# A change to a kernel

A Trainium2 kernel in Tile. Each change is traced through the code before it is run; then its result is given, and at the end why.

## The reference

~~~python
import math
import jax, jax.numpy as jnp
from jax import lax
import numpy as np
D_MODEL = 1024
BATCH = 1
SEQ = 1024
DEPTH = 1
CHUNK = 64
D_MIX = D_MODEL
POOL_W = D_MIX // 2
POOL_WINDOWS = (2, 4, 8, 16)
N_POOL = len(POOL_WINDOWS)
POOL_GROUP = POOL_W // N_POOL
ATT_W = D_MIX - POOL_W
N_HEADS = 8
HEAD_DIM = ATT_W // N_HEADS
LEFT_CHUNKS = 8
BAND = (LEFT_CHUNKS + 1) * CHUNK
MAX_REL = 128
N_REL = 2 * MAX_REL + 1
D_FF = 2816
CONV_K = 3
PLE_DIM = 256
IN_COLS = POOL_W + 3 * ATT_W
EPS = 1e-6
kernel_name = "hybrid_pool_chunkattn_convffn_ple"
def rmsnorm(x, g):
    xf = x.astype(jnp.float32)
    y = xf * lax.rsqrt(jnp.mean(xf * xf, axis=-1, keepdims=True) + EPS)
    return (y * g.astype(jnp.float32)).astype(x.dtype)
def pool_mixer(u, w, b, scale):
    B, S, _ = u.shape
    ug = u.reshape(B, S, N_POOL, POOL_GROUP).astype(jnp.float32)
    cs = jnp.cumsum(ug, axis=1)
    cs = jnp.concatenate([jnp.zeros_like(cs[:, :1]), cs], axis=1)
    t = jnp.arange(S)
    pooled = []
    for gi, win in enumerate(POOL_WINDOWS):
        start = jnp.maximum(t + 1 - win, 0)
        cnt = (t + 1 - start).astype(jnp.float32)
        s = cs[:, t + 1, gi] - cs[:, start, gi]
        pooled.append(s / cnt[None, :, None])
    y = (jnp.stack(pooled, axis=2) - ug).astype(u.dtype)
    y = jnp.einsum('bsgc,gcd->bsgd', y, w) + b.reshape(N_POOL, POOL_GROUP)
    return y.reshape(B, S, POOL_W) * scale
def _rel_index():
    i = np.arange(CHUNK)[:, None]
    j = np.arange(BAND)[None, :]
    dist = i + LEFT_CHUNKS * CHUNK - j
    return (np.clip(dist, -MAX_REL, MAX_REL) + MAX_REL).astype(np.int32)
def chunk_attention(q, k, v, rel_bias):
    B, S, H, Dh = q.shape
    nc = S // CHUNK
    pad = LEFT_CHUNKS * CHUNK
    kp = jnp.pad(k, ((0, 0), (pad, 0), (0, 0), (0, 0)))
    vp = jnp.pad(v, ((0, 0), (pad, 0), (0, 0), (0, 0)))
    bias = rel_bias.astype(jnp.float32)[:, _rel_index()]
    qc = q.reshape(B, nc, CHUNK, H, Dh).transpose(1, 0, 2, 3, 4)
    scale = 1.0 / math.sqrt(Dh)
    band_pos = jnp.arange(BAND)
    def one_chunk(args):
        c, qb = args
        kb = lax.dynamic_slice_in_dim(kp, c * CHUNK, BAND, axis=1)
        vb = lax.dynamic_slice_in_dim(vp, c * CHUNK, BAND, axis=1)
        s = jnp.einsum('bqhd,bkhd->bhqk', qb, kb).astype(jnp.float32) * scale + bias
        valid = band_pos + c * CHUNK >= pad
        s = jnp.where(valid[None, None, None, :], s, -jnp.inf)
        pr = jax.nn.softmax(s, axis=-1).astype(vb.dtype)
        return jnp.einsum('bhqk,bkhd->bqhd', pr, vb)
    out = lax.map(one_chunk, (jnp.arange(nc), qc))
    return out.transpose(1, 0, 2, 3, 4).reshape(B, S, H * Dh)
def causal_dwconv(h, w, b):
    S = h.shape[1]
    hp = jnp.pad(h, ((0, 0), (CONV_K - 1, 0), (0, 0)))
    y = hp[:, 0:S] * w[0]
    for kk in range(1, CONV_K):
        y = y + hp[:, kk:kk + S] * w[kk]
    return y + b
def setup_inputs(seed: int = 0) -> dict:
    key = jax.random.key(seed)
    ks = jax.random.split(key, 20)
    f32 = jnp.float32
    nrm = lambda k, shape, s: (jax.random.normal(k, shape, f32) * s).astype(f32)
    return {
        "x": nrm(ks[0], (BATCH, SEQ, D_MODEL), 1.0),
        "p": nrm(ks[1], (DEPTH, BATCH, SEQ, PLE_DIM), 1.0),
        "norm_mix_g": 1.0 + nrm(ks[2], (DEPTH, D_MODEL), 0.02),
        "w_in": nrm(ks[3], (DEPTH, D_MODEL, IN_COLS), D_MODEL ** -0.5),
        "pool_w": nrm(ks[4], (DEPTH, N_POOL, POOL_GROUP, POOL_GROUP), POOL_GROUP ** -0.5),
        "pool_b": nrm(ks[5], (DEPTH, POOL_W), 0.01),
        "pool_scale": 1.0 + nrm(ks[6], (DEPTH, POOL_W), 0.1),
        "rel_bias": nrm(ks[7], (DEPTH, N_HEADS, N_REL), 0.5),
        "w_out": nrm(ks[8], (DEPTH, D_MIX, D_MODEL), 0.5 * D_MIX ** -0.5),
        "norm_ffn_g": 1.0 + nrm(ks[9], (DEPTH, D_MODEL), 0.02),
        "w_up": nrm(ks[10], (DEPTH, D_MODEL, 2 * D_FF), D_MODEL ** -0.5),
        "conv_w": nrm(ks[11], (DEPTH, CONV_K, D_FF), CONV_K ** -0.5),
        "conv_b": nrm(ks[12], (DEPTH, D_FF), 0.01),
        "w_down": nrm(ks[13], (DEPTH, D_FF, D_MODEL), 0.5 * D_FF ** -0.5),
        "norm_ple_g": 1.0 + nrm(ks[14], (DEPTH, D_MODEL), 0.02),
        "w_ple_gate": nrm(ks[15], (DEPTH, D_MODEL, D_MODEL), D_MODEL ** -0.5),
        "b_ple_gate": nrm(ks[16], (DEPTH, D_MODEL), 0.01),
        "w_ple": nrm(ks[17], (DEPTH, PLE_DIM, D_MODEL), 0.5 * PLE_DIM ** -0.5),
        "final_g": 1.0 + nrm(ks[18], (D_MODEL,), 0.02),
    }
def reference(x, p, norm_mix_g, w_in, pool_w, pool_b, pool_scale, rel_bias, w_out,
              norm_ffn_g, w_up, conv_w, conv_b, w_down, norm_ple_g, w_ple_gate,
              b_ple_gate, w_ple, final_g):
    B, S, _ = x.shape
    h = x
    for i in range(DEPTH):
        hn = rmsnorm(h, norm_mix_g[i])
        z = hn @ w_in[i]
        u = z[..., :POOL_W]
        q, k, v = jnp.split(z[..., POOL_W:], 3, axis=-1)
        q = q.reshape(B, S, N_HEADS, HEAD_DIM)
        k = k.reshape(B, S, N_HEADS, HEAD_DIM)
        v = v.reshape(B, S, N_HEADS, HEAD_DIM)
        a = pool_mixer(u, pool_w[i], pool_b[i], pool_scale[i])
        o = chunk_attention(q, k, v, rel_bias[i])
        h = h + jnp.concatenate([a, o], axis=-1) @ w_out[i]
        hn = rmsnorm(h, norm_ffn_g[i])
        up = hn @ w_up[i]
        gt, val = up[..., :D_FF], up[..., D_FF:]
        gt = causal_dwconv(gt, conv_w[i], conv_b[i])
        h = h + (jax.nn.gelu(gt, approximate=False) * val) @ w_down[i]
        hn = rmsnorm(h, norm_ple_g[i])
        gate = jax.nn.sigmoid(hn @ w_ple_gate[i] + b_ple_gate[i])
        h = h + gate * (p[i] @ w_ple[i])
    return rmsnorm(h, final_g)
_drawn_inputs = setup_inputs
def setup_inputs(seed=0):
    import zlib
    import numpy as np
    out = dict(_drawn_inputs(seed))
    spreads = {}
    factors = {'norm_mix_g': 8.0,
     'pool_b': 42.288,
     'rel_bias': 3.711,
     'norm_ffn_g': 6.795,
     'conv_b': 39.396,
     'norm_ple_g': 64.0,
     'b_ple_gate': 64.0,
     'final_g': 8.423,
     'p': 2.801,
     'w_ple_gate': 4.211,
     'w_ple': 2.81}
    for name, (base, spread) in spreads.items():
        noise = np.random.default_rng([zlib.crc32(name.encode()), seed]).standard_normal(out[name].shape)
        drawn = base * np.exp(spread * noise) if base else spread * noise
        out[name] = __import__('jax').numpy.asarray(drawn.astype(out[name].dtype))
    for name, factor in factors.items():
        out[name] = (out[name] * factor).astype(out[name].dtype)
    return out
~~~

## The kernel

This version passes the check below. Parts that the changes do not touch are left out, as marked.

~~~python
import numpy as np
import concourse.bass as bass
import concourse.tile as tile
from concourse import mybir
F32 = mybir.dt.float32
F32R = mybir.dt.float32r
AF = mybir.ActivationFunctionType
ALU = mybir.AluOpType
P = 128
SEQ = 1024
D = 1024
KT = D // P
NTOK = SEQ // P
N_HEADS = 8
HD = 64
# ... lines 16 to 28 left out
C_PS = C_PB + 4
C_GF = C_PS + 4
C_GP = C_GF + KT
C_BG = C_GP + KT
C_GL = C_BG + KT
# ... lines 34 to 55 left out
AHEAD = 60
UNITS = [(c, ts) for c in range(N_HEADS // 2) for ts in [(0, 1)] + [(t,) for t in range(2, NTOK)]]
NU = len(UNITS)
PER = NU // (N_HEADS // 2)
# ... lines 60 to 66 left out
def block_at(k, t):
    t0, t1 = group_at(t)
    return t1 * t + k if t0 == 0 else 5 * (t - t0) + k - t + 4 - max(0, 4 - t0)
def trunk(tc, xT, pT, vecs, w_qk0, w_in, w_v, bias, counts, pool_w, w_out, w_up, w_down,
          w_gate, w_ple, out):
    nc = tc.nc
    act, dve, pe, pool, sp = nc.scalar, nc.vector, nc.tensor, nc.gpsimd, nc.sync
    with tc.tile_pool(name="sb", bufs=1) as sb, \
            tc.tile_pool(name="ps", bufs=1, space=bass.MemoryType.PSUM) as pp, \
# ... lines 76 to 92 stand in the diff
            return ap.bitcast(F32)
        def mm3(ps, ahi, alo, bhi, blo, first, last, more=False):
            pe.matmul(ps, ahi, bhi, start=first, stop=False, skip_group_check=more)
            pe.matmul(ps, ahi, blo, start=False, stop=False, skip_group_check=more)
            pe.matmul(ps, alo, bhi, start=False, stop=last, skip_group_check=more)
        def split(src, hi, lo, pinned=False):
            both = (act.activation(hi, src, AF.Copy),
                    dve.tensor_tensor(lo, src, rv(hi), ALU.subtract))
            if pinned:
                for i in both:
                    tc.keep_in_program_order(i)
        mhalf = small[:, 0:1]
        pool.memset(mhalf, -0.5)
        pool.memset(ident, 0.0)
        pool.affine_select(out=ident, in_=ident, compare_op=ALU.not_equal, fill=1.0, base=0,
                           pattern=[[-1, P]], channel_multiplier=1)
        act.activation(small[:, 1:2], mhalf, AF.Exp)
# ... lines 110 to 119 stand in the diff
                 + [r(120 + 4 * s + 2 * y, 512).rearrange("p (k c) -> p k c", k=4) for y in range(2)] for s in range(3)]
        PT = [r(132 + 14 * y, 3584).rearrange("p (b x q) -> p b x q", x=2, q=P) for y in range(2)]
        raw = [f(4 * s, 1024) for s in range(2)]
        rstd_bc = f(8, 1024)
        biasb = [f(b, 640) for b in (12, 14.5, 57.875)]
        Sb = [f(b, 640) for b in (17, 19.5)]
        o32 = f(22, 4096).rearrange("p (h t) -> p h t", h=4)
        qk32 = [f(38 + 4 * s, 1024) for s in range(2)]
# ... lines 128 to 138 left out
        def load(src, n=1024):
            t = raw[rawn[0] % 2][:, 0:n]
            rawn[0] += 1
            sp.dma_start(t, src)
# ... lines 143 to 147 left out
        def v_mm(t, k, ps, wv):
            ts_ = slice((t % 4) * P, (t % 4 + 1) * P)
            mm3(ps, XTH[t // 4][:, k, ts_], XTL[t // 4][:, k, ts_], wv[0][:, k], wv[1][:, k],
# ... lines 151 to 153 left out
        def start_mm(k):
            for h in range(2):
                for c in range(2):
                    mm3(PS[:, 2 * c + h], w0h[:, k, c * P:(c + 1) * P], w0l[:, k, c * P:(c + 1) * P],
                        XTH[h][:, k], XTL[h][:, k], k == 0, k == KT - 1)
# ... lines 159 to 163 left out
        dve.memset(rv(warm), 0.0)
# ... lines 165 to 167 left out
        def squared(k):
            act.activation(xraw[k], xraw[k], AF.Square)
            if k:
                dve.tensor_tensor(xraw[0], xraw[0], xraw[k], ALU.add)
        for k in range(KT):
            xs = xraw[k]
            for h in range(2):
                sp.dma_start(xs[:, h * 512:(h + 1) * 512], xT[k, :, h * 512:(h + 1) * 512])
                if k == 0 and h == 0:
                    act.dma_start(vec, vecs)
                if k % 2 and h:
                    sp.dma_start(wvraw[k // 2], w_v[0, :, (k - 1) * 256:(k + 1) * 256])
                if (k, h) in blocks:
                    ka, ke = blocks[k, h]
                    sp.dma_start(wq[:, ka:ke], w_qk0[:, ka * 256:ke * 256].rearrange("p (k c) -> p k c", c=256))
            g = vec[:, C_GMIX + k:C_GMIX + k + 1]
            for h in range(2):
                xk = xs[:, h * 512:(h + 1) * 512]
                act.activation(XTH[h][:, k], xk, AF.Copy, scale=g)
                dve.scalar_tensor_tensor(XTL[h][:, k], xk, g, rv(XTH[h][:, k]), ALU.mult, ALU.subtract)
                if h == 0:
                    split(wq[:, k], w0h[:, k], w0l[:, k])
            if k % 2:
                wv = wvraw[k // 2].rearrange("p (k c) -> p k c", k=2)
                split(wv, wv1[0][:, k - 1:k + 1], wv1[1][:, k - 1:k + 1])
# ... lines 193 to 199 left out
        sp.dma_start(cnt, counts)
        for t in range(NTOK):
            pe.matmul(PS[:, 7, t:t + 1], xraw[0][:, t * P:(t + 1) * P], ones, start=True, stop=True)
        dve.tensor_scalar(rstd_tok, PS[:, 7, 0:NTOK], 1.0 / D, EPS, ALU.mult, ALU.add)
        pool.tensor_tensor(rstd_tok, rstd_tok, mhalf.to_broadcast([P, NTOK]), ALU.pow)
        start_mm(KT - 1)
        start_v(KT - 1)
        def v_outs(t, half, ps):
# ... lines 208 to 214 stand in the diff
            for fn in v_outs(t, half, ps):
                fn()
        def qk_out(c, h, ps):
            hs = slice(h * 512, (h + 1) * 512)
            dve.tensor_tensor(qk32[c][:, hs], ps, rstd_bc[:, hs], ALU.mult)
        laid = set()
        pending, now, owed = [], [0.0], set()
        def push(t, *fns):
            for n, fn in enumerate(fns):
                pending.append((t + 0.8 * n, len(pending), fn))
        def flush():
# ... lines 226 to 228 left out
            for _, _, fn in todo:
                fn()
        def lay(c, x, h):
            z = slice(h * 512, (h + 1) * 512)
            def last(fn):
                fn()
                laid.add((c, x, h))
            src = qk32[x][:, z]
            if x:
                hi, lo = [a[:, z] for a in K[c % 2]]
                return [lambda: act.activation(hi, src, AF.Copy),
                        lambda: last(lambda: dve.tensor_tensor(lo, src, rv(hi), ALU.subtract))]
            hi, lo = [a[:, z] for a in Q]
            return [lambda: act.activation(hi, src, AF.Copy, scale=-0.125),
                    lambda: last(lambda: dve.scalar_tensor_tensor(lo, src, -0.125, rv(hi), ALU.mult, ALU.subtract))]
        later, tail = [], []
        def run_later(n):
            for fn in later[:n]:
                fn()
            del later[:n]
        def rstd_rows(h):
# ... lines 250 to 252 left out
            act.activation(rstd_bc[:, h * 512:(h + 1) * 512], PS[:, 7], AF.Copy)
# ... lines 254 to 260 left out
        for t in range(VT0, NTOK):
# ... lines 262 to 269 left out
        def load_bias(h):
            b = biasb[h % 3]
            sp.dma_start(b, bias[h])
            def turned():
# ... lines 274 to 277 left out
        def softmax(todo, valued):
            for i, (x, b, ps, S, s_) in enumerate(todo):
# ... lines 280 to 287 left out
                def scaled(x=x, S=S, s_=s_):
                    if x:
                        act.activation(S, S, AF.Copy, scale=s_[:, 2:3])
                    else:
                        dve.tensor_scalar(S, S, s_[:, 2:3], None, ALU.mult)
# ... lines 293 to 298 left out
        def scores(u):
            c, ts = UNITS[u]
            Kh, Kl = K[c % 2]
            todo = []
            for z, t in enumerate(ts):
# ... lines 304 to 313 left out
                for x in range(2):
                    p0 = places[x][0]
                    ps = PS[:, p0:p0 + 3:2, 0:wide] if nk > 3 else PS[:, p0, 0:n]
# ... lines 317 to 319 left out
        def probs_t(u):
            c, ts = UNITS[u]
            total = key_tiles(u)
            def place(x, m):
                n = 2 * m + x
                return (2, HD * n) if n < 8 else (6, 384 + HD * (n - 8))
            for x in range(2):
                for m in range(total):
                    bank, col = place(x, m)
                    for y in range(2):
                        pe.transpose(PS[:, bank + y, col:col + HD], Sb[x][halves[y], m * P:(m + 1) * P],
                                     ident[halves[y], halves[y]], tile_position=(HD * y, 0))
            todo, m = [], 0
            for t in ts:
                nk = min(t + 1, BANDT)
                b0 = block_at(t + 1 - nk, t)
                for a, b in ((0, min(nk, 4)), (4, nk)):
                    if b > a:
                        bank, col = place(0, m + a)
                        todo.append((b0 + a, b0 + b, bank, PS[:, bank:bank + 2, col:col + 2 * HD * (b - a)]))
                m += nk
            return todo
        def probs_out(todo, valued):
            for a, b, bank, ps in todo:
                src = ps.rearrange("p a (n q) -> p n a q", q=HD)
                hi, lo = [pt[:, a:b].rearrange("p k x (a q) -> p (k x) a q", a=2) for pt in PT]
                far = bank > 3
                push(3.5 if far else 0.0, lambda hi=hi, src=src: act.activation(hi, src, AF.Copy))
                push((3.55 if valued else 4.4) if far else 2.5 if valued else 3.7,
                     lambda lo=lo, src=src, hi=hi: dve.tensor_tensor(lo, src, rv(hi), ALU.subtract))
        credit, turns, valued = 0.0, [], [False]
        def values(u):
            nonlocal credit
            c_, ts = UNITS[u]
            if not is_last(u):
                return
            t0, t1 = group_at(ts[-1])
            n, by = t1 - t0, 4 if t0 else t1
            while c_ >= 2 and len(v_ready) < t1 or u < NU - 1 and at[0] < 2.3:
# ... lines 359 to 362 left out
            reach = {k: (max(t0, k), min(t1, k + BANDT)) for k in range(max(0, t0 - 4), t1)}
            wide = [k for k, (a, b) in reach.items() if b - a == n]
# ... lines 365 to 367 left out
            free = (bankn[0] + 1) % 2
            if n == 2:
                bank = free if u < NU - 1 else 5
                Os = [PS[:, bank, 256 * j:256 * j + 256] for j in range(2)]
            else:
                Os = [PS[:, bank, 0:n * P] for bank in (5, free)]
            todo = [(part, k) for part in range(2) for k in keys]
            for j in range(2):
# ... lines 376 to 382 stand in the diff
            for j in range(2):
                a = halves[j]
                dve.tensor_tensor(o32[a, c_, t0 * P:t1 * P], Os[j][a], otmp[a, 0:n * P], ALU.add)
        nw = [0]
        bankn = [0]
        at = [0]
        blocks_, ready = [8 + 1, 4 + 1, 8 + 2, 4 + 2, 8 + 3, None, 4 + 3, 2, 3, 0, 1], {}
        wvr, wv2, there = [], [], set()
        def slot(last=None):
            if last is not None:
                assert unit_at[0] >= NU - 1
                return [None] + [r((142, 156)[last] + 2 * y, 512).rearrange("p (k c) -> p k c", k=4) for y in range(2)]
            nw[0] += 1
            return wring[(nw[0] - 1) % 3]
        def split_later(parts, soon=False):
            t = now[0] - 0.3 if soon else max(5.2, now[0] + 0.4)
            for i, (name, src, hi, lo) in enumerate(parts):
                def low(name=name, src=src, hi=hi, lo=lo):
                    (pool if name[0] in (4 + 1, 8 + 2, 4 + 2, 8 + 3, 2) else dve).tensor_tensor(lo, src, rv(hi), ALU.subtract)
                    there.add(name)
                push(t + 0.7 * i * (not soon), lambda src=src, hi=hi: act.activation(hi, src, AF.Copy))
                push(t + (0.25 + 0.02 * i if soon else 0.8 + 0.7 * i), low)
        def v_weights(z):
            wv2.append([w[0] for w in (slot(), slot())] if z == 0 else [slot()[0], r(156, 1024).rearrange("p (k c) -> p k c", k=4)])
            split_later([(("v", z, k), wvr[z][:, k], wv2[z][0][:, k], wv2[z][1][:, k])
                         for k in (slice(0, 2), slice(2, 4))], z == 1)
        def v_load(z):
            wvr.append(load(w_v[1, :, z * 1024:(z + 1) * 1024]).rearrange("p (k c) -> p k c", k=4))
        def weights(ct, half):
            if (ct, half) in ready:
                return
            if half == 0:
                raws_[ct] = load(w_in[ct]).rearrange("p (k c) -> p k c", k=KT)
            _, hi, lo = slot(half if ct == blocks_[-1] else None)
            ready[ct, half] = hi, lo
            split_later([((ct, half), raws_[ct][:, 4 * half:4 * half + 4], hi, lo)], ct == 4 + 3)
        raws_ = {}
        def project(ct, evac, wait=None):
# ... lines 421 to 423 left out
            behind = blocks_[blocks_.index(ct) + 1] if ct != blocks_[-1] else ""
            for h in range(2):
                bankn[0] += 1
                bank = bankn[0] % 2
                if bank in owed:
                    flush()
                for k in range(KT):
# ... lines 431 to 434 left out
                    hi, lo = ready[ct, k // 4]
                    mm3(PS[:, bank], hi[:, k % 4], lo[:, k % 4], XTH[h][:, k], XTL[h][:, k], k == 0, k == KT - 1)
                    if (h, k) == ((1, 0) if behind == blocks_[-1] else (0, 2)) and behind != "":
                        v_load(0) if behind is None else weights(behind, 0)
# ... lines 439 to 444 left out
                if wait:
                    while not all((wait[0], x, h) in laid for x in wait[1]):
# ... lines 447 to 449 left out
        def project_v():
# ... lines 451 to 453 left out
            for t0 in range(0, NTOK, 2):
                bankn[0] += 1
                bank = bankn[0] % 2
# ... lines 457 to 461 left out
                for i, (t, z) in enumerate(order):
                    ps = PS[:, bank, 256 * (t % 2):256 * (t % 2) + 256]
# ... lines 464 to 473 left out
                for z in range(2):
                    t = t0 + z
                    hi, lo = v_outs(t, 1, PS[:, bank, 256 * z:256 * z + 256])
# ... lines 477 to 487 left out
        def project_u(g):
            def evac(h, ps):
                hs = slice(h * 512, (h + 1) * 512)
# ... lines 491 to 496 left out
            eng, queue = (pool, later) if g != 1 else (dve, tail)
# ... lines 498 to 521 left out
        def mix(g, between=None):
            yh, yl = ya[g]
            a32 = a32s[g % 2]
            for h in range(2):
                hs = slice(h * 512, (h + 1) * 512)
                ps = PS[:, 6 + h]
                gs = slice(g * P, (g + 1) * P)
                mm3(ps, pwh[:, gs], pwl[:, gs], yh[:, hs], yl[:, hs], True, True)
                act.activation(a32[:, hs], ps, AF.Identity, bias=pbs[:, g:g + 1],
                               scale=vec[:, C_PS + g:C_PS + g + 1])
            if between:
                between()
            for h in range(2):
                hs = slice(h * 512, (h + 1) * 512)
# ... lines 536 to 575 left out
        def unit(u):
# ... lines 577 to 579 left out
            if u < NU:
                c, ts = UNITS[u]
# ... lines 582 to 654 left out
        HS = [slice(0, 512), slice(512, 1024)]
        H = [f(8 + 4 * d, 1024) for d in range(KT)]
# ... lines 657 to 661 left out
        class Norm:
            def __init__(self, ts, acc, sq, ssq_bank, out_bank, whole=True):
                self.whole = whole
                self.ts, self.acc, self.sq, self.n = ts, acc, sq, 0
                self.nt = (ts.stop - ts.start) // P
                z = nst[0]
                self.ssq = PS[:, ssq_bank, 4 * z:4 * z + self.nt]
                self.out = PS[:, out_bank, 0:self.nt * P]
                self.s = stat[z % len(stat)][:, 0:self.nt]
                nst[0] += 1
            def add(self, d, eng=dve):
                src = H[d][:, self.ts]
                self.q = self.sq[self.n % len(self.sq)]
                if self.n == 0:
                    act.activation(self.acc, src, AF.Square)
                else:
                    act.activation(self.q, src, AF.Square)
                    if self.n < KT - 1 or self.whole:
                        eng.tensor_tensor(self.acc, self.acc, self.q, ALU.add)
                self.n += 1
            def sums(self):
                for t in range(self.nt):
                    ts_ = slice(t * P, (t + 1) * P)
                    pe.matmul(self.ssq[:, t:t + 1], self.acc[:, ts_], ones, start=True, stop=self.whole)
                    if not self.whole:
                        pe.matmul(self.ssq[:, t:t + 1], self.q[:, ts_], ones, start=False, stop=True)
                dve.tensor_scalar(self.s, self.ssq, 1.0 / D, EPS, ALU.mult, ALU.add)
                pool.tensor_tensor(self.s, self.s, mhalf.to_broadcast([P, self.nt]), ALU.pow)
            def rows(self, dst=None):
                for t in range(self.nt):
                    pe.transpose(self.out[:, t * P:(t + 1) * P], self.s[:, t:t + 1].to_broadcast([P, P]), ident)
                if dst is not None:
                    act.activation(dst, self.out, AF.Copy)
# ... lines 695 to 697 left out
        norm_a = Norm(HS[0], tmp[0], tmp[2:3], 6, 6)
        norm_b = Norm(HS[1], tmp[1], tmp[3:4], 6, 6, False)
# ... lines 700 to 704 left out
        v_pool = tc.tile_pool(name="v", bufs=1)
        V = v_pool.__enter__().tile([P, SEQ], F32, name="V")
# ... lines 707 to 743 left out
        def summed(to, a, b, op=ALU.add):
# ... lines 745 to 775 left out
        def product(bank, first):
            i = done[0]
            prepare(i + 1)
            form = forms[order[i][1]]
# ... lines 780 to 786 left out
        b11, b21, b12, b22 = hn[0][0:4], hn[0][4:8], hn[1][0:4], hn[1][4:8]
# ... lines 788 to 820 left out
        def keep(dst, bank, scale=1.0):
            with tc.high_priority(AHEAD):
                act.activation(dst, PS[:, bank], AF.Copy, scale=scale)
        def seed(to, bank, scale=1.0):
# ... lines 825 to 868 left out
        def values_in(ts, negative=None):
# ... lines 870 to 883 left out
        def store(dst, ts=slice(0, SEQ)):
# ... lines 885 to 898 left out
        def down_mm(d, h, bank, ws, gs):
            for i in range(2):
                w_, a = ws[i], gs[i]
                mm3(PS[:, bank], w_[0][:, d * P:(d + 1) * P], w_[1][:, d * P:(d + 1) * P],
                    a[:, h * 512:(h + 1) * 512], a[:, 1024 + h * 512:1024 + (h + 1) * 512], i == 0, i == 1)
        def down_add(d, h, bank):
            dve.tensor_tensor(H[d][:, HS[h]], H[d][:, HS[h]], PS[:, bank], ALU.add)
# ... lines 906 to 947 left out
        def ask():
            if not raws:
                return
            for side in "wa":
                for kind in ("one", "grow"):
                    queue = todo_of[side, kind]
                    while queue:
# ... lines 955 to 961 left out
                        grown = parts(side, g, n)[1]
# ... lines 963 to 981 left out
        def split_next(pinned=False):
# ... lines 983 to 993 left out
            for side in "wa":
                sign = -1.0 if side == "a" and n in NEGATIVE else 1.0
                for j in range(2):
                    t = raws[side, buffer(side, n), j]
                    hi, lo = pairs[side, j]
# ... lines 999 to 1007 left out
        def down_next():
# ... lines 1009 to 1012 left out
            for d in range(4):
                for j in range(2):
                    (whi, wlo), (ahi, alo) = pairs["w", j], pairs["a", j]
                    ds_ = slice(d * P, (d + 1) * P)
                    mm3(PS[:, 4 + d], whi[:, ds_], wlo[:, ds_], ahi, alo, fresh and j == 0, j == 1, not fresh)
                to, h = {1: (4, 1), 5: (4, 1), 6: (4, 1), 7: (4, 1), 2: (0, 0), 4: (4, 0), 3: (0, 1)}[n]
# ... lines 1019 to 1023 left out
        def downs(fi, at):
            return {n: [down_next] for i, n in enumerate(steps[fi]) if i in at}
        for fi in range(4):
            up(fi, negative(fi))
            if fi == 0:
                b_pool = tc.tile_pool(name="bq", bufs=1)
                bp = b_pool.__enter__()
# ... lines 1031 to 1033 left out
                for s, side in enumerate("wa"):
                    for j in range(2):
                        p_ = spots[2 * s + j]
                        pairs[side, j] = p_[:, 0:512], p_[:, 512:1024]
                        for q, kind in enumerate(("one", "grow")):
# ... lines 1039 to 1042 left out
            if fi == 2:
                for d in range(4):
                    for a, b, op in ((H[4 + d][:, HS[0]], H[4 + d][:, HS[1]], ALU.subtract),
                                     (H[d][:, HS[1]], H[4 + d][:, HS[1]], ALU.add)):
# ... lines 1047 to 1054 left out
        gv2 = [r(64 + 8 * s, 2048) for s in range(2)]
        wd2 = [(r(8 * s, 1024), r(8 * s + 4, 1024)) for s in range(2)]
        wp = [(r(44 + 8 * k, 1024), r(48 + 8 * k, 1024)) for k in range(2)]
        pt = [[(r(b, 512), r(b + 2, 512)) for b in (96 + 16 * h, 104 + 16 * h)] for h in range(2)]
        banks = (4, 5, 6, 7, 0, 2, 1, 3)
# ... lines 1060 to 1062 left out
        for k in range(2):
            pieces += [(w_ple[k, :, ts], wp[k][0][:, ts], wp[k][1][:, ts]) for ts in HS]
        for z, fi in enumerate(last_f):
            pieces += [(w_down[fi, :, ts], wd2[z][0][:, ts], wd2[z][1][:, ts]) for ts in HS]
        pieces += [(pT[k, :, HS[1]], *pt[1][k]) for k in range(2)]
        npiece = [0]
        def late_pairs(n):
            for _ in range(n):
                src, hi, lo = pieces[npiece[0]]
                t = late[npiece[0]]
                npiece[0] += 1
                with tc.issue_after(newest[0].ins):
                    sp.dma_start(t, src)
                split(t, hi, lo, True)
        up(last_f[0], None, downs(last_f[0], (3, 5)))
        hooks = downs(last_f[1], (0, 2, 4, 6))
        hooks.setdefault(1, []).insert(0, lambda: store(gv2[0]))
        for n, many in ((6, 2), (7, 4), (4, 6)):
# ... lines 1081 to 1158 stand in the diff
        def emit(norm):
            n = 1024 // (norm.nt * P)
            for d in range(0, KT, n):
                h_ = HH[:, d:d + n, norm.ts]
# ... lines 1163 to 1231 stand in the diff
                o, ps = outs[t][:, zs], PS[:, turned[t][z]]
                if t:
                    dve.tensor_scalar(o, ps, norm.s[:, t:t + 1], None, ALU.mult)
# ... lines 1235 to 1242 stand in the diff
    w_in = i["w_in"][0]
    w_up = i["w_up"][0]
    d = {}
    d["xT"] = c(x.T).reshape(KT, P, SEQ)
    d["pT"] = c(i["p"][0, 0].T).reshape(2, P, SEQ)
    def cols(v, n):
        return np.asarray(v).reshape(n, P).T
    cw = i["conv_w"][0]
    d["vecs"] = c(np.concatenate(
        [cols(i["norm_mix_g"][0], KT)] + [cols(cw[j], NF) for j in range(3)]
        + [cols(i["conv_b"][0], NF), cols(i["pool_b"][0], 4), cols(i["pool_scale"][0], 4)]
        + [cols(i[n], KT) for n in ("norm_ffn_g", "norm_ple_g", "b_ple_gate", "final_g")], axis=1))
    wt = w_in.reshape(KT, P, 16, P).transpose(2, 1, 0, 3)
    d["w_qk0"] = c(np.concatenate([wt[4], wt[8]], axis=2)).reshape(P, KT * 2 * P)
    d["w_in"] = c(wt[:12]).reshape(12, P, D)
    d["w_v"] = c(w_in[:, 1536:].reshape(KT, P, 2, 256).transpose(2, 1, 0, 3)).reshape(2, P, KT * 256)
    ii = np.arange(P)[:, None] + 512 - np.arange(BANDT * P)[None, :]
    d["bias"] = c(i["rel_bias"][0][:, np.clip(ii, -MAX_REL, MAX_REL) + MAX_REL])
    d["counts"] = np.tile((1.0 / np.arange(1, 17)).astype(np.float32)[None, :], (P, 1))
    d["pool_w"] = c(i["pool_w"][0].transpose(1, 0, 2)).reshape(P, 512)
# ... lines 1263 to 1269 stand in the diff
    import concourse.bacc as bacc
    from concourse.bass_utils import run_bass_kernel_spmd
    data = _layout({k: np.asarray(v) for k, v in inputs.items()})
    nc = bacc.Bacc("TRN2", target_bir_lowering=False, num_devices=1, dynamic_dma_scratch_size=1024)
    arrays, args = {}, []
    for name, a in data.items():
        arrays[f"in_{name}"] = a
        args.append(nc.dram_tensor(f"in_{name}", a.shape, mybir.dt.from_np(a.dtype), kind="ExternalInput").ap())
    out = nc.dram_tensor("out_h", (D * SEQ,), F32, kind="ExternalOutput").ap()
    with tile.TileContext(nc) as tc:
        trunk(tc, *args, out)
    r = run_bass_kernel_spmd(nc, [arrays], core_ids=[0])
    o = r.results[0]["out_h"]
    return np.concatenate([o[:D * 768].reshape(D, 768).T, o[D * 768:].reshape(256, D)]).reshape(1, SEQ, D)
~~~

## The check

Each version is built for the chip and then run in the instruction-level simulator with its race detector on. The run must end, and the outputs must be finite and agree with the reference within bounds. A version can fail by a data race, a semaphore race, a deadlock, NaN or inf, wrong values, a read of memory that it has not written, or a refusal by the build. The simulator fills memory that was never written with NaN and refuses most reads of bytes that still belong to an earlier tile. Tile gives a tile its slot at its first write; tiles of one tag take their slots in the order in which the code first writes them, while other ready work may be reordered; a deadlock over slots is found when the kernel is built. The race detector takes semaphore waits and drains, with what follows from them, as order. Queue order serves between TensorE's matmuls and transposes, except in the row-tile case below; on another engine it does not order a compute instruction's write after an earlier compute instruction's read, whatever the distance. It also counts as data races, when nothing orders them, two engines on one PSUM bank and 32-partition quadrant, reads included; two matmuls from different row tiles of one tiling mode into one bank and quadrant; and two Pool instructions in which different Q7 cores both read or both write the same 16 partitions, the cores being counted from each operand's start partition. A wait on an engine's compute instruction covers its earlier compute instructions. Most reads of SBUF or PSUM bytes last written under another tensor's name are refused, padding included.

## Change 1, to the kernel above

~~~diff
--- before.py
+++ after.py
@@ -76,17 +76,21 @@
             tc.manual_schedule(engines={mybir.EngineType.PE}):
         vec = sb.tile([P, NVEC], F32, name="vec")
         small = sb.tile([P, 88], F32, name="small")
-        R = sb.tile([P, 32768], F32R, name="R")
+        R = sb.tile([P, 24576], F32R, name="R")
         F = sb.tile([P, 15488], F32, name="F")
         ident = sb.tile([P, P], F32, name="ident")
         PS = pp.tile([P, 8, 512], F32, name="PS")
+        r_pool = tc.tile_pool(name="r2", bufs=1)
+        R2 = r_pool.__enter__().tile([P, 8192], F32R, name="R2")
         b_pool = tc.tile_pool(name="b1", bufs=1)
         B = b_pool.__enter__().tile([P, 8192], F32R, name="B")
         KW = 256
         def r(kb, n):
             if kb >= 128:
                 return B[:, int((kb - 128) * KW):int((kb - 128) * KW) + n]
-            return R[:, int(kb * KW):int(kb * KW) + n]
+            to, kb = ((R, kb) if kb < 16 else (R2, kb - 16) if kb < 32 else (R, kb - 16) if kb < 80 else
+                      (R2, kb - 64) if kb < 96 else (R, kb - 32))
+            return to[:, int(kb * KW):int(kb * KW) + n]
         def f(kb, n):
             return F[:, int(kb * KW):int(kb * KW) + n]
         def rv(ap):
@@ -110,10 +114,8 @@
         rstd_tok = small[:, 8:16]
         st = [small[:, b:b + 3] for b in (24, 27, 30, 33, 56, 59, 62, 66)]
         cnt = small[:, 40:56]
-        xh = [r(32 * h, 8192) for h in range(2)]
-        XTH = [a[:, 0:4096].rearrange("p (k t) -> p k t", k=KT) for a in xh]
-        XTL = [a[:, 4096:8192].rearrange("p (k t) -> p k t", k=KT) for a in xh]
-        V = r(64, 8192).rearrange("p (k h c) -> p k h c", k=NTOK, h=N_HEADS)
+        XTH, XTL = [[r(32 * h + 16 * y, 4096).rearrange("p (k t) -> p k t", k=KT) for h in range(2)] for y in range(2)]
+        V = [r(64 + 4 * t, 1024).rearrange("p (h c) -> p h c", h=N_HEADS) for t in range(NTOK)]
         Q = [r(96 + 4 * x, 1024) for x in range(2)]
         K = [[r(104 + 8 * s + 4 * x, 1024) for x in range(2)] for s in range(2)]
         wring = [[r(120 + 4 * s, 1024).rearrange("p (k c) -> p k c", k=4)]
@@ -208,7 +210,7 @@
             s = rstd_tok[:, t:t + 1]
             pv = ps.rearrange("p (h c) -> p h c", h=4)
             hs = slice(4 * half, 4 * half + 4)
-            hi, lo = V[:, t, hs, 0:HD], V[:, t, hs, HD:2 * HD]
+            hi, lo = V[t][:, hs, 0:HD], V[t][:, hs, HD:2 * HD]
             return (lambda: act.activation(hi, pv, AF.Copy, scale=s),
                     lambda: dve.scalar_tensor_tensor(lo, pv, s, rv(hi), ALU.mult, ALU.subtract))
         def v_out(t, half, ps):
@@ -376,7 +378,7 @@
                 for n_, (part, k) in enumerate(todo):
                     a, b = reach[k]
                     b0 = block_at(k, a)
-                    pe.matmul(Os[j][:, (a - t0) * P:(b - t0) * P].rearrange("p (t q) -> p t q", q=P), V[:, k, 2 * c_ + j],
+                    pe.matmul(Os[j][:, (a - t0) * P:(b - t0) * P].rearrange("p (t q) -> p t q", q=P), V[k][:, 2 * c_ + j],
                               PT[part][:, b0:b0 + by * (b - a - 1) + 1:by, j], start=n_ == 0, stop=n_ == len(todo) - 1)
             for j in range(2):
                 act.activation(otmp[halves[j], 0:n * P], Os[j][halves[1 - j]], AF.Copy)
@@ -1081,78 +1083,142 @@
             hooks.setdefault(n, []).insert(0, lambda many=many: late_pairs(many))
         up(last_f[1], gv2[1], hooks)
         b_pool.__exit__(None, None, None)
+        v_pool.__exit__(None, None, None)
+        r_pool.__exit__(None, None, None)
         b_pool = tc.tile_pool(name="po", bufs=1)
-        PO = b_pool.__enter__().tile([P, 7168], F32, name="PO")
-        po = [PO[:, 512 * n:512 * (n + 1)] for n in range(14)] + [V[:, 0:512], V[:, 512:1024]]
+        PO = b_pool.__enter__().tile([P, 8192], F32, name="PO")
+        po = [PO[:, 512 * n:512 * (n + 1)] for n in range(16)]
+        g_pool = tc.tile_pool(name="g12", bufs=1)
+        G12 = g_pool.__enter__().tile([P, 8192], F32R, name="G12")
         for d in range(4):
             dve.tensor_tensor(H[4 + d][:, HS[0]], H[4 + d][:, HS[0]], H[4 + d][:, HS[1]], ALU.add)
-        wg = [(r(b, 1024), r(b + 4, 1024)) for b in (16, 24, 80, 88, 44, 52)] + [(r(b, 1024), r(b + 8, 1024)) for b in (96, 112)]
-        hp = [[(r(b, 512), r(b + 2, 512)) for b in bs]
-              for bs in ((100, 108, 116, 124, 32, 36, 40, 60), (0, 4, 8, 12, 64, 68, 72, 76))]
-        rawg = [f(44, 1024), f(48, 1024), f(52.25, 1024)]
-        ng = [0]
-        def gate_weights(ks):
-            for k in ks:
-                t = rawg[ng[0] % 3]
-                ng[0] += 1
-                sp.dma_start(t, w_gate[k])
-                split(t, *wg[k])
+        GF = {n: [(r(b, 512), r(b + 2, 512)) for b in bs] for n, bs in {
+            6: (100, 108, 116, 124), 4: (44, 48, 52, 56), 7: (0, 4, 8, 12), 5: (96, 104, 112, 120),
+            3: (64, 68, 72, 76)}.items()}
+        for n in (1, 2):
+            GF[n] = [(G12[:, b * 512:(b + 1) * 512], G12[:, (b + 1) * 512:(b + 2) * 512]) for b in range(8 * n - 8, 8 * n, 2)]
+        WG = [[r(b + 2 * y, 512).rearrange("p (k c) -> p k c", k=4) for y in range(2)] for b in (32, 36, 40, 60)]
         rst2 = f(48.25, SEQ)
-        norm_a = Norm(HS[0], f(56.25, 512), [f(58.25, 512)], 5, 1)
-        norm_b = Norm(HS[1], f(52.25, 512), [f(54.25, 512)], 4, 1)
-        def weighted2(h, k, src=None):
-            hi, lo = hp[h][k]
-            src, g = H[k][:, HS[h]] if src is None else src, vec[:, C_GP + k:C_GP + k + 1]
-            act.activation(hi, src, AF.Copy, scale=g)
-            dve.scalar_tensor_tensor(lo, src, g, rv(hi), ALU.mult, ALU.subtract)
-        def normed2(k):
-            t = f(44 + 2 * (k % 2), 512)
-            dve.tensor_tensor(t, H[k][:, HS[1]], rst2[:, HS[1]], ALU.mult)
-            weighted2(1, k, t)
-        ple_banks = (0, 1, 2, 4, 5, 6, 7, 3)
+        norm_a = Norm(HS[0], f(56.25, 512), [f(58.25, 512)], 3, 3)
+        norm_b = Norm(HS[1], f(52.25, 512), [f(54.25, 512)], 4, 4)
+        rawg = [f(44 + 2 * s, 512) for s in range(2)]
+        grown = [f(56.25, 512), f(58.25, 512)]
+        zt = [f(2 * s, 512) for s in range(4)]
+        t7 = zt
+        b22, t6, t4 = f(48.25, 512), [f(50.25, 512), f(40, 512)], f(42, 512)
+        outs = [f(40, 1024), f(44, 1024)]
+        BX, BY = (4, 5, 6, 7), (0, 1, 2, 3)
+        BW, BZ = (4, 5, 4, 5), (6, 7, 6, 0)
+        gorder = [(p, n) for n in (1, 2) for p in range(4)]
+        for q in (0, 2):
+            gorder += [(p, n) for n in (6, 7, 4, 5) for p in (q, q + 1)]
+            gorder += [(p, 3) for p in ((0,) if q == 0 else (1, 2, 3))]
+        gsource = {1: ((0, 0),), 2: ((0, 1),), 4: ((4, 1),), 7: ((4, 0), (0, 0)), 5: ((4, 0), (4, 1)),
+                   6: ((4, 0), (4, 1), (0, 0)), 3: ((0, 1),)}
+        gfetched, gprepared, gdone = [0], [0], [0]
+        graw, gowner = {}, [None] * len(rawg)
+        def gfetch(upto):
+            while gfetched[0] < min(upto, len(gorder)):
+                p, n = gorder[gfetched[0]]
+                if n in (6, 3):
+                    if p >= len(grown):
+                        return
+                    t = grown[p]
+                    if n == 3 and (p, 6) not in graw:
+                        return
+                else:
+                    free = [z for z, o in enumerate(gowner) if o is None]
+                    if not free:
+                        return
+                    gowner[free[0]] = (p, n)
+                    t = rawg[free[0]]
+                for z, (o, half) in enumerate(gsource[n]):
+                    src = w_gate[p + o, :, half * 512:(half + 1) * 512]
+                    if z or n == 3:
+                        pool.dma_start(t, src, accum_op=ALU.add)
+                    else:
+                        sp.dma_start(t, src)
+                graw[p, n] = t
+                gfetched[0] += 1
+        def gprepare(upto, eng=pool):
+            while gprepared[0] < min(upto, len(gorder)):
+                i = gprepared[0]
+                gfetch(i + 1)
+                p, n = gorder[i]
+                hi, lo = WG[i % 4]
+                src = graw[p, n].rearrange("p (k c) -> p k c", k=4)
+                with tc.high_priority(AHEAD):
+                    act.activation(hi, src, AF.Copy)
+                    eng.tensor_tensor(lo, src, rv(hi), ALU.subtract)
+                if (p, n) in gowner:
+                    gowner[gowner.index((p, n))] = None
+                gprepared[0] += 1
+                gfetch(gprepared[0] + 4)
+        def gproduct(bank, first, ts=slice(0, 512), more=False):
+            p, n = gorder[gdone[0]]
+            hi, lo = WG[gdone[0] % 4]
+            for k in range(4):
+                bh, bl = GF[n][k]
+                mm3(PS[:, bank, ts], hi[:, k], lo[:, k], bh[:, ts], bl[:, ts], first and k == 0, k == 3,
+                    not first)
+            if not more:
+                gdone[0] += 1
+                gprepare(gdone[0] + 4)
+        def gain(k):
+            return vec[:, C_GP + k:C_GP + k + 1]
+        def form(n, k, src, scale=None):
+            hi, lo = GF[n][k]
+            if scale is None:
+                split(src, hi, lo)
+            else:
+                act.activation(hi, src, AF.Copy, scale=scale)
+                dve.scalar_tensor_tensor(lo, src, scale, rv(hi), ALU.mult, ALU.subtract)
         def ple_mm(h, d, bank):
             ds_ = slice(d * P, (d + 1) * P)
             for k in range(2):
                 mm3(PS[:, bank], wp[k][0][:, ds_], wp[k][1][:, ds_], *pt[h][k], k == 0, k == 1)
             act.activation(po[8 * h + d], PS[:, bank], AF.Copy)
+        ple_banks = (0, 1, 2, 4, 5, 6, 7, 3)
         for d in range(KT):
             ple_mm(0, d, ple_banks[d])
-        gate_weights(range(4))
+        gprepare(4, dve)
+        for d in range(KT):
+            ple_mm(1, d, ple_banks[d])
         for d in range(KT):
             down_mm(d, 0, banks[d], wd2, gv2)
             down_add(d, 0, banks[d])
-            norm_a.add(d)
-            ple_mm(1, d, banks[(d + 4) % 8])
+            norm_a.add(d, pool)
+            form(1 if d < 4 else 2, d % 4, H[d][:, HS[0]], gain(d))
         for d in range(4):
             dve.tensor_tensor(H[d][:, HS[1]], H[d][:, HS[1]], H[4 + d][:, HS[1]], ALU.subtract)
-        for k in range(KT):
-            weighted2(0, k)
-        gate_weights(range(4, 8))
-        for d in range(KT):
-            down_mm(d, 1, banks[d], wd2, gv2)
-            down_add(d, 1, banks[d])
-        for d in range(KT):
-            norm_b.add(d)
-        def gate_mm(d, a, b, bank, amid=None):
-            ds_ = slice(d * P, (d + 1) * P)
-            ts_ = slice(a % 512, a % 512 + b - a)
-            for k in range(KT):
-                hi, lo = hp[a // 512][k]
-                mm3(PS[:, bank, 0:b - a], wg[k][0][:, ds_], wg[k][1][:, ds_], hi[:, ts_], lo[:, ts_],
-                    k == 0, k == KT - 1)
-                if k == 5 and amid:
-                    amid()
-        def gate_out(d, a, b, bank, t):
-            t, ps = t[:, 0:b - a], PS[:, bank, 0:b - a]
-            if a < 512:
-                dve.tensor_tensor(t, ps, rst2[:, a:b], ALU.mult)
-                ps = t
-            act.activation(t, ps, AF.Sigmoid, bias=vec[:, C_BG + d:C_BG + d + 1])
-            dve.tensor_tensor(t, po[8 * (a // 512) + d][:, a % 512:a % 512 + b - a], t, ALU.mult)
-            dve.tensor_tensor(H[d][:, a:b], H[d][:, a:b], t, ALU.add)
+        for z, d in enumerate((0, 4, 1, 5, 2, 6, 3, 7)):
+            down_mm(d, 1, banks[z], wd2, gv2)
+            down_add(d, 1, banks[z])
+            norm_b.add(d, pool)
+            if d > 3:
+                k, s = d - 4, d % 2
+                act.activation(b22, H[d][:, HS[1]], AF.Copy, scale=gain(d))
+                dve.scalar_tensor_tensor(t7[k], H[k][:, HS[1]], gain(k), b22, ALU.mult, ALU.subtract)
+                dve.scalar_tensor_tensor(t6[s], H[k][:, HS[0]], gain(k), t7[k], ALU.mult, ALU.subtract)
+                form(6, k, t6[s])
+                dve.scalar_tensor_tensor(t4, H[d][:, HS[0]], gain(d), t6[s], ALU.mult, ALU.subtract)
+                form(4, k, t4)
+        for k in range(4):
+            form(7, k, t7[k])
+        for k in range(4):
+            pool.tensor_tensor(t7[k], H[k][:, HS[0]], H[k][:, HS[1]], ALU.subtract)
+            form(5, k, t7[k], gain(k))
+        rawg += [f(40 + 2 * s, 512) for s in range(2)]
+        gowner += [None] * 2
         def final_g(d, ts):
             h_ = H[d][:, ts]
             act.activation(h_, h_, AF.Copy, scale=vec[:, C_GL + d:C_GL + d + 1])
+        def gate_out(d, a, b, t, ps=None):
+            t = t[:, 0:b - a]
+            dve.tensor_tensor(t, t if ps is None else ps, rst2[:, a:b], ALU.mult)
+            act.activation(t, t, AF.Sigmoid, bias=vec[:, C_BG + d:C_BG + d + 1])
+            dve.tensor_tensor(t, po[8 * (a // 512) + d][:, a % 512:a % 512 + b - a], t, ALU.mult)
+            dve.tensor_tensor(H[d][:, a:b], H[d][:, a:b], t, ALU.add)
         HH = f(8, 8192).rearrange("p (d t) -> p d t", d=KT)
         out_f = out[0:D * 768].rearrange("(d t) -> d t", t=768)
         out_t = out[D * 768:].rearrange("(t d) -> t d", d=D)
@@ -1163,69 +1229,106 @@
                 dve.tensor_tensor(h_, h_, norm.out.unsqueeze(1).to_broadcast([P, n, norm.nt * P]), ALU.mult)
                 for e in range(d, d + n):
                     sp.dma_start(out_f[e * P:(e + 1) * P, norm.ts], H[e][:, norm.ts])
-        turned = [(0, 1), (3, 7)]
-        outs = [f(40, 1024), f(44, 1024)]
+        turned = [(2, 3), (4, 5)]
         def turn(es):
             for t in range(2):
                 for e in es:
                     pe.transpose(PS[:, turned[t][e // 4], e % 4 * P:(e % 4 + 1) * P],
                                  H[e][:, 768 + t * P:896 + t * P], ident)
-        zt = [f(2 * s, 512) for s in range(4)]
-        whole = KT - 3
-        units = [(0, d, 0, 512) for d in range(KT)] + [(1, d, 512, 1024) for d in range(whole)]
-        units += [(g, d, 256 * g + 256, 256 * g + 512) for g in (1, 2) for d in range(whole, KT)]
-        squares, square = f(52.25, 512), f(54.25, 512)
-        last = [Norm(slice(0, 512), f(40, 512), [f(42, 512)], 4, 1),
-                Norm(slice(512, 768), squares[:, 0:256], [square[:, 0:256]], 4, 0),
-                Norm(slice(768, 1024), squares[:, 256:512], [square[:, 256:512]], 4, 1, False)]
+        last = [Norm(slice(0, 512), f(52.25, 512), [f(54.25, 512)], 1, 1)]
+        nzt = [0]
+        def spare():
+            nzt[0] += 1
+            return zt[(nzt[0] - 1) % 4]
         def add_both(d):
-            act.activation(square if d else squares, H[d][:, HS[1]], AF.Square)
-            if d:
+            n = last[1].n
+            act.activation(square if n else squares, H[d][:, HS[1]], AF.Square)
+            if n:
                 dve.tensor_tensor(squares, squares, square, ALU.add)
-            last[1].n = last[2].n = d + 1
-        def scaled():
-            last[1].rows()
-            emit(last[1])
-        gate_banks = (7, 2, 3)
-        for i, (g, d, a, b) in enumerate(units):
-            gate_mm(d, a, b, gate_banks[i % 3], scaled if (g, d) == (2, whole + 1) else None)
-            if i == 0:
-                norm_a.sums()
-                continue
+            last[1].n = last[2].n = n + 1
+        def first_half(d, bank):
+            gate_out(d, 0, 512, spare(), PS[:, bank])
+            last[0].add(d, pool)
+            final_g(d, HS[0])
+        def second_half(d, t, ps=None):
+            gate_out(d, 512, 1024, t, ps)
+            add_both(d)
+            final_g(d, HS[1])
+        def quick(fn, *args, **kw):
+            with tc.high_priority(AHEAD):
+                fn(*args, **kw)
+        def gstep():
+            p, n = gorder[gdone[0]]
+            x, y, w, z = BX[p], BY[p], BW[p], BZ[p]
+            gproduct({1: x, 2: x, 6: y, 7: y, 4: w, 5: z, 3: z}[n], n in (1, 5))
+            if n == 1:
+                quick(act.activation, PS[:, y], PS[:, x], AF.Copy, scale=-1.0)
+            elif n == 2:
+                first_half(p, x)
+            elif n == 6:
+                quick(act.activation, kept_u[p % 2], PS[:, y], AF.Copy)
+            elif n == 7:
+                quick(act.activation, PS[:, w], PS[:, y], AF.Copy)
+            elif n == 4:
+                first_half(p + 4, w)
+            elif n == 5:
+                k = kept_p[p % 2]
+                quick(act.activation, k, PS[:, z], AF.Copy)
+                quick(dve.tensor_tensor, PS[:, z], PS[:, z], kept_u[p % 2], ALU.subtract)
+                dve.tensor_tensor(k, PS[:, y], k, ALU.subtract)
+                second_half(p + 4, k)
+            elif n == 3:
+                second_half(p, spare(), PS[:, z])
+        after = {(0, 1): norm_a.sums, (1, 1): lambda: norm_a.rows(rst2[:, HS[0]]), (1, 2): norm_b.sums,
+                 (2, 2): lambda: norm_b.rows(rst2[:, HS[1]]),
+                 (0, 2): lambda: [form(3, k, H[4 + k][:, HS[1]], gain(4 + k)) for k in range(4)]}
+        def run_to(end):
+            while gorder[gdone[0]] != end:
+                at_ = gorder[gdone[0]]
+                gstep()
+                after.get(at_, lambda: None)()
+        run_to((0, 6))
+        g_pool.__exit__(None, None, None)
+        g_pool = tc.tile_pool(name="gk", bufs=1)
+        GK = g_pool.__enter__().tile([P, 8192], F32, name="GK")
+        gk = [GK[:, 512 * n:512 * (n + 1)] for n in range(16)]
+        grown += gk[0:2]
+        kept_u, kept_p, squares, square = gk[2:4], gk[4:6], gk[6], gk[7]
+        last += [Norm(slice(512, 768), squares[:, 0:256], [square[:, 0:256]], 1, 1),
+                 Norm(slice(768, 1024), squares[:, 256:512], [square[:, 256:512]], 1, 1, False)]
+        run_to((1, 3))
+        ends = [(p, h) for h in range(2) for p in (1, 2, 3)]
+        gprepare(len(gorder))
+        base = gdone[0]
+        for i, (p, h) in enumerate(ends):
+            gdone[0] = base + p - 1
+            ts = slice(h * 256, h * 256 + 256)
+            gproduct(BZ[p], False, ts, True)
+            a = 512 + h * 256
+            gate_out(p, a, a + 256, spare(), PS[:, BZ[p], ts])
+            last[1 + h].add(p)
+            final_g(p, slice(a, a + 256))
             if i == 1:
-                norm_a.rows(rst2[:, HS[0]])
+                last[0].sums()
             if i == 2:
-                norm_b.sums()
-            for z in ((0, 1) if i == 1 else (i,)):
-                gz, dz, az, bz = units[z]
-                gate_out(dz, az, bz, gate_banks[z % 3], zt[z % 4])
-                if bz - az == 512 and gz:
-                    add_both(dz)
-                else:
-                    last[gz].add(dz)
-                final_g(dz, slice(az, bz))
-            if i == 3:
-                norm_b.rows(rst2[:, HS[1]])
-            if 3 <= i < 7:
-                for k in range(2 * i - 6, 2 * i - 4):
-                    normed2(k)
-            if (g, d) in ((1, 2), (2, whole)):
-                last[g - 1].sums()
-            if (g, d) == (1, 3):
                 last[0].rows()
                 emit(last[0])
+            if i == 4:
+                last[1].sums()
+        last[1].rows()
+        emit(last[1])
         norm = last[-1]
-        ssq = PS[:, 4:6, 40]
+        ssq = PS[:, 1:8:6, 300]
         def last_sums(src, first):
             for t in range(2):
                 pe.matmul(ssq[:, t:t + 1], src[:, t * P:(t + 1) * P], ones, start=first, stop=not first)
-        turn(range(6))
+        turn((0, 4, 5, 6, 7, 1))
         last_sums(norm.acc, True)
-        turn(range(6, 7))
+        turn((2,))
         last_sums(norm.q, False)
         dve.tensor_scalar(norm.s, ssq, 1.0 / D, EPS, ALU.mult, ALU.add)
         pool.tensor_tensor(norm.s, norm.s, mhalf.to_broadcast([P, 2]), ALU.pow)
-        turn(range(7, KT))
+        turn((3,))
         for z in range(2):
             zs = slice(z * 512, (z + 1) * 512)
             for t in range(2):
@@ -1235,8 +1338,8 @@
                 else:
                     act.activation(o, ps, AF.Copy, scale=norm.s[:, t:t + 1])
                 (act if z > t else sp).dma_start(out_t[t * P:(t + 1) * P, zs], o)
+        g_pool.__exit__(None, None, None)
         b_pool.__exit__(None, None, None)
-        v_pool.__exit__(None, None, None)
 def _layout(i):
     c = np.ascontiguousarray
     x = i["x"][0]
@@ -1263,7 +1366,7 @@
     d["w_out"] = c(i["w_out"][0].reshape(8, P, 2, 512).transpose(2, 0, 1, 3))
     d["w_up"] = c(w_up.reshape(KT, P, 2, NF, P).transpose(3, 2, 1, 0, 4)).reshape(NF, 2, P, D)
     d["w_down"] = c(i["w_down"][0].reshape(NF, P, D))
-    d["w_gate"] = c(i["w_ple_gate"][0].reshape(KT, P, D))
+    d["w_gate"] = c(i["w_ple_gate"][0].reshape(KT, P, KT, P).transpose(2, 1, 0, 3)).reshape(KT, P, D)
     d["w_ple"] = c(i["w_ple"][0].reshape(2, P, D))
     return d
 def kernel(**inputs):
~~~

### Trace

1. The hunks in order.
 - R shrinks to 24576 words. A new R2 (8192) sits in pool r2, and `r()` remaps kb into R, R2 or B.
 - XTH and XTL become four separate 4096-word views. V becomes a list of eight 1024-word views.
 - `v_outs` and the value matmul index `V[t]` and `V[k]`.
 - In the tail, v and r2 close, PO grows to 8192 and G12 (8192) opens. The gate becomes a seven-product scheme (`gorder`, `gfetch`, `gprepare`, `gproduct`, `gstep`) with buffers GF, WG, rawg, grown and zt, and banks BX, BY, BW, BZ.
 - `last` and `turned` get new places. GK replaces G12 partway. The output is turned in banks 2 to 5.
 - Pool exits move, and `w_gate` is laid out per output block.

2. Remap. kb 0..16 goes to R 0..16, 16..32 to R2 0..16, 32..80 to R 16..64, 80..96 to R2 16..32, and 96..128 to R 64..96. R ends at 96 KiB = 24576 words. XTH uses r(0) and r(32); XTL uses r(16) and r(48). Each is 16 KiB and stays inside one range. V[3] ends at 80 and V[4] starts there. The printed `gv2`, `wd2`, `wp`, `pt` and `wring` cross no boundary. Uses in the left-out lines cannot be checked.

3. Space and pool order. At the start, 128 KiB of R becomes 96 + 32, which is unchanged. In the tail, 96 + 32 (PO) + 32 (G12) equals the former 128 + 28 (PO) + 4 (V). Exits run bq, v, r2, then g12, gk, po: last opened, first closed. After r2 closes, the new GF and WG use kb 0..16, 32..80 and 96..128 only, so none touches R2. Closed.

4. Are the GF places free when written? GF[4] (44..60) lies over `wp`, and both `ple_mm` loops precede `form(4, ...)`. GF[5] and GF[6] (96..128) lie over `pt`, likewise finished. GF[7] (0..16) lies over `wd2`, and `form(7, ...)` follows the last `down_mm`. GF[3] (64..80) lies over `gv2` and is formed after product (0,2). Closed.

5. Operand legality. Pool's new operations (`t7`, `norm.add(d, pool)`, `eng.tensor_tensor(lo, ...)`) use SBUF only. The Vector operations on `PS[:, z]` and `PS[:, y]` have one PSUM input each. The accumulating DMAs are issued from Pool, which the Trainium skill on DMA requires. Closed.

6. `gorder` by index: 0..3 are (p,1); 4..7 are (p,2); 8 (0,6), 9 (1,6), 10 (0,7), 11 (1,7), 12 (0,4), 13 (1,4), 14 (0,5), 15 (1,5), 16 (0,3); 17..24 repeat for p = 2, 3; 25..27 are (1..3, 3). There are 28 in all.

7. First fetches, with two raw slots, in `gprepare(4, dve)`:
 - i=0: index 0 goes to slot 0 and is freed; `gfetch(5)` puts 1 in slot 0 and 2 in slot 1, then stops.
 - i=1: slot 0 is freed and takes 3.
 - i=2: slot 1 is freed and takes 4.
 - i=3: slot 0 is freed and takes 5.
 The end state is gprepared=4, gfetched=6, with slots holding 5 and 4.

8. Floor of F. `norm_a = Norm(HS[0], f(56.25, 512), ...)` and `grown = [f(56.25, 512), f(58.25, 512)]`. So grown[0] is exactly `norm_a.acc`. Is acc read before grown[0] is written? The read is `norm_a.sums`, held in `after[(0, 1)]`. In `run_to` it is called after `gstep()` for (0,1) returns.

9. That `gstep`: `gproduct` raises gdone to 1 and calls `gprepare(5)`. Before this, `rawg += ...` and `gowner += [None] * 2` made four slots: [5, 4, None, None].
 - i=4: index 4 is split and slot 1 is freed.
 - gprepared becomes 5, and `gfetch(9)` runs. Index 6 takes slot 1 and index 7 takes slot 2.
 - Index 8 is (0,6). `p >= len(grown)` is 0 >= 2, false, so `t = grown[0]`. One `sp.dma_start(t, src)` and two accumulating `pool.dma_start(t, src, accum_op=ALU.add)` are traced.
 So three writes of `w_gate` pieces replace `norm_a.acc` before `norm_a.sums` is traced. Tile keeps dependencies in trace order, so the DMA waits for the earlier Pool adds and the matmul waits for the DMA. There is no race, but the sums read weights. With only two slots, index 7 would have stopped the fetch; the added two let it through.

10. Effect. `sums` takes `self.acc[:, ts_]` against `ones`, a signed sum of 128 weight sums per column. acc should hold squares. The weights have spread about 4.2/32 = 0.13 and three are added, so each column sum is about ±2.6. `1.0 / D` and EPS give about ±0.0025. EPS = 1e-6 does not keep it positive, so about half of the 512 values are negative. `pool.tensor_tensor(self.s, ..., ALU.pow)` with exponent -0.5 on a negative base gives NaN. `norm_a.rows(rst2[:, HS[0]])` spreads it. `gate_out` multiplies by rst2, applies Sigmoid and adds the result into H, so NaN reaches the output.

11. `norm_b` similarly. Its acc is f(52.25), and `last[0]` also has f(52.25). `first_half(0, x)` runs inside the step for (0,2), and `last[0].add` at n=0 writes Square into that place. `norm_b.sums` runs only after (1,2). The second half's norm is therefore also computed from foreign data; this one stays positive, so it gives wrong values rather than NaN.

12. PSUM bits. Bank 3 serves `norm_a.sums` and its transposes, then is BY[3], seeded by ScalarE at (3,1) and accumulated with start=False. The Trainium skill on PSUM says `first_mm` clears the whole bank's bits and ScalarE does not set them. Whether an fp32 `pe.transpose` carries that flag is not printed, so columns 0..383 may be overwritten instead of added to. Left as possible; bank 4 with norm_b has the same question.

13. GK. G12 closes after `run_to((0, 6))`, when products 1 and 2 are all traced. For n = 6 or 3 with p >= 2, `gfetch` returns until `grown += gk[0:2]`. By then gprepared is 12 and index 17 is not yet needed. Closed.

14. Weighing. No build refusal, cycle or unordered pair shows in the printed lines. Step 9 happens on every schedule because it is fixed by trace order, and step 10 makes it NaN at the first norm of the tail. The wrong values of step 11 and the possible loss of step 12 come later. The forecast is a failure through NaN in the gate's first-half norm.

Verdict before the run: it produces NaN or inf (chance of passing: 4 in 100).

### Result

The version produced NaN or inf.

~~~text
NonfiniteError: PS_68 has 31232 nan elements, 47.65625%
~~~

## Trying a fix

Steps 9 and 10 name it: 31232 of `PS_68` is 244 of one bank's 512 token columns, over 128 partitions, as `norm_a.rows` transposes them. The sums need an earlier place; step 11 shows the same slip for `norm_b.acc`, and step 12 leaves as possible a loss of the accumulate bits of banks 3 and 4.

~~~diff
--- before.py
+++ after.py
@@ -1100,6 +1100,6 @@
         WG = [[r(b + 2 * y, 512).rearrange("p (k c) -> p k c", k=4) for y in range(2)] for b in (32, 36, 40, 60)]
         rst2 = f(48.25, SEQ)
-        norm_a = Norm(HS[0], f(56.25, 512), [f(58.25, 512)], 3, 3)
-        norm_b = Norm(HS[1], f(52.25, 512), [f(54.25, 512)], 4, 4)
+        norm_a = Norm(HS[0], f(56.25, 512), [f(58.25, 512)], 7, 7)
+        norm_b = Norm(HS[1], f(52.25, 512), [f(54.25, 512)], 7, 7)
         rawg = [f(44 + 2 * s, 512) for s in range(2)]
         grown = [f(56.25, 512), f(58.25, 512)]
@@ -1280,6 +1280,7 @@
             elif n == 3:
                 second_half(p, spare(), PS[:, z])
-        after = {(0, 1): norm_a.sums, (1, 1): lambda: norm_a.rows(rst2[:, HS[0]]), (1, 2): norm_b.sums,
-                 (2, 2): lambda: norm_b.rows(rst2[:, HS[1]]),
+        norm_a.sums()
+        after = {(1, 1): lambda: (norm_a.rows(rst2[:, HS[0]]), norm_b.sums()),
+                 (2, 1): lambda: norm_b.rows(rst2[:, HS[1]]),
                  (0, 2): lambda: [form(3, k, H[4 + k][:, HS[1]], gain(4 + k)) for k in range(4)]}
         def run_to(end):
~~~

`norm_a.sums` now precedes the fetch of (0,6), and `norm_b.sums` precedes the first `last[0].add`. Both norms finish in bank 7 before product (3,1), which starts with `start=True`, so banks 3 and 4 keep the bits that the seeded products need. No space is added. The seven products, recounted, give the four output blocks. The remaining risk is a fault in left-out lines or a race later in the tail that the NaN hid. Chance of passing: 78 in 100.

The patched version passed the check.

The run confirms the patch as a whole, in the simulator and not on a chip. It cures the fault and keeps the scheme. Neither the earlier sums nor the move to bank 7 was tested alone, so the bit loss is not proven. "as `norm_a.rows` transposes them" is likely only: the message names no instruction. The patch also changes TensorE's order: it now meets `norm_a.sums`, which waits for Pool's adds, ahead of product (0,1).

## Why change 1 failed

Tile keeps dependencies in traced order, so a write traced ahead of a read of the same bytes reaches them first: the order is sound and the data foreign. Before the change the last of `rawg`, `f(52.25, 1024)`, ended where `norm_a.acc` began, and no fetch touched that place. A chip would be harmed: the same ordered program would normalise by sums of weights. Its result for a negative base is not run.

The trace in hindsight. Step 9 decided it, with the address match of step 8.

Step 11 has one false claim, "this one stays positive". `first_half(0, x)` runs at (0,2), after `norm_a.rows` at (1,1). The Square placed in f(52.25) is therefore of an H[0] already NaN in 244 of 512 columns.

The overlap in step 11 is real.

The accumulate-bit doubt of step 12 is not settled, for no run kept banks 3 and 4 with the sums mended. The patched version avoids it: both norms use bank 7 and are done with it after (2,1), and that bank's next product, (3,1), starts with `first` true.

Step 2 rested partly on left-out lines. Step 4 is wrong in one place, without effect on its conclusion: only GF[5] lies over `pt`, which fills 96..100, 104..108, 112..116 and 120..124, while GF[6] starts at 100, 108, 116 and 124, in the gaps.

To carry over. When a prefetch queue reuses a norm's accumulator, run the queue by hand with its current slot count and check that the fetch is traced after the read of that accumulator; slots added midway let it run further ahead.
